# A change to a kernel

A Trainium2 kernel in Tile. Each change is traced through the code before it is run; then its result is given, and at the end why.

## The reference

~~~python
import numpy as np
def setup_inputs():
    num_nodes, in_features, out_features = 4096, 64, 64
    num_edges = 50000
    n_heads = 4
    return {
        "x": np.random.randn(num_nodes, in_features).astype(np.float32),
        "edge_index": np.random.randint(0, num_nodes, (2, num_edges)).astype(np.int32),
        "weight": np.random.randn(n_heads, in_features, out_features).astype(np.float32) * 0.02,
        "att_src": np.random.randn(n_heads, out_features).astype(np.float32) * 0.02,
        "att_dst": np.random.randn(n_heads, out_features).astype(np.float32) * 0.02,
    }
def reference(x: np.ndarray, edge_index: np.ndarray, weight: np.ndarray,
              att_src: np.ndarray, att_dst: np.ndarray) -> np.ndarray:
    num_nodes, in_features = x.shape
    n_heads, _, out_features = weight.shape
    x_proj = np.zeros((n_heads, num_nodes, out_features), dtype=np.float32)
    for h in range(n_heads):
        x_proj[h] = x @ weight[h]
    src_nodes = edge_index[0]
    dst_nodes = edge_index[1]
    num_edges = len(src_nodes)
    edge_scores = np.zeros((n_heads, num_edges), dtype=np.float32)
    for h in range(n_heads):
        src_att = np.sum(x_proj[h, src_nodes] * att_src[h], axis=-1)
        dst_att = np.sum(x_proj[h, dst_nodes] * att_dst[h], axis=-1)
        edge_scores[h] = src_att + dst_att
    edge_scores = np.where(edge_scores > 0, edge_scores, 0.2 * edge_scores)
    output = np.zeros((n_heads, num_nodes, out_features), dtype=np.float32)
    for h in range(n_heads):
        for i in range(num_edges):
            dst = dst_nodes[i]
            src = src_nodes[i]
            output[h, dst] += np.exp(edge_scores[h, i]) * x_proj[h, src]
    for h in range(n_heads):
        for dst in range(num_nodes):
            edges_to_dst = np.where(dst_nodes == dst)[0]
            if len(edges_to_dst) > 0:
                total = np.sum(np.exp(edge_scores[h, edges_to_dst]))
                output[h, dst] /= (total + 1e-8)
    return output.transpose(1, 0, 2).reshape(num_nodes, -1).astype(np.float32)
import numpy as _np_drawn
_drawn = setup_inputs
def setup_inputs():
    _np_drawn.random.seed(189195722)
    return _drawn()
~~~

## The kernel

This version passes the check below.

~~~python
import dataclasses
from contextlib import ExitStack
import numpy as np
import concourse.bass as bass
import concourse.tile as tile
from concourse import mybir
from concourse._compat import with_exitstack
from concourse.masks import make_identity
P = 128
ALPHA = 0.2
F32 = mybir.dt.float32
BF16 = mybir.dt.bfloat16
I32 = mybir.dt.int32
OP = mybir.AluOpType
ACTF = mybir.ActivationFunctionType
AX = mybir.AxisListType.X
PSUM = bass.MemoryType.PSUM
L = 512
RUN = 8
NR = P // RUN
RL = RUN * L
W1 = 256
W2 = 128
BD = 125
KPAD = float(1 << 24)
def av(a, off, *dims):
    return dataclasses.replace(a, offset=a.offset + off, ap=[list(a.ap[0])] + [list(d) for d in dims])
@with_exitstack
def kernel_body(ctx: ExitStack, tc: tile.TileContext, x: bass.AP, edge_index: bass.AP,
                         weight: bass.AP, att_src: bass.AP, att_dst: bass.AP, out: bass.AP):
    nc = tc.nc
    V, S, G, T = nc.vector, nc.scalar, nc.gpsimd, nc.tensor
    N, Din = x.shape
    H, _, Dout = weight.shape
    E = edge_index.shape[1]
    NB = N // P
    ND = -(-N // BD)
    NI = -(-ND // 8)
    SG = N // NR
    C = H * Dout
    CW = C + H
    XC = Din + 2 * H
    assert (N, Din, H, Dout) == (4096, 64, 4, 64)
    E0, rem = divmod(E, P)
    EL = E0 + (rem > 0)
    assert EL <= L
    t64 = edge_index.tensor
    ei = dataclasses.replace(t64, shape=[t64.shape[0], t64.shape[1], 2], dtype=I32).ap()
    skey1 = nc.dram_tensor("gat_sorted1", (1, P * L + W1), F32).ap()
    skey2 = nc.dram_tensor("gat_sorted2", (1, P * L + W2), I32).ap()
    bin_dram = nc.dram_tensor("gat_bins", (8 * NI, 2, NR, W2), BF16).ap()
    cst = ctx.enter_context(tc.tile_pool(name="cst", bufs=1))
    order = ExitStack()
    order.enter_context(tc.manual_schedule())
    eS = cst.tile([P, EL, 2], I32)
    eD = cst.tile([P, EL, 2], I32)
    EH = EL // 2
    for e in (slice(0, EH), slice(EH, E0)):
        for t, k, eng in ((eS, 0, nc.sync), (eD, 1, nc.scalar)):
            eng.dma_start(out=t[:, e, :], in_=ei[k, 0:P * E0, :].rearrange("(p e) c -> p e c", p=P)[:, e, :])
    if rem:
        r0 = rem // 32 * 32
        V.memset(eS[r0:P, E0, :], N)
        V.memset(eD[r0:P, E0, :], 0)
        for t, k, eng in ((eS, 0, nc.sync), (eD, 1, nc.scalar)):
            eng.dma_start(out=t[0:rem, E0, :], in_=ei[k, P * E0:E, :])
    pidx = cst.tile([P, 1], I32)
    G.iota(pidx[:], pattern=[[1, 1]], base=0, channel_multiplier=1)
    io = cst.tile([P, P], I32)
    G.iota(io[:], pattern=[[1, P]], base=0, channel_multiplier=0)
    ident = cst.tile([P, P], F32)
    make_identity(nc, ident[:])
    def bits(name, shift, mask):
        i = cst.tile([P, 1], I32, name=f"{name}_i")
        f = cst.tile([P, 1], F32, name=f"{name}_f")
        V.tensor_scalar(out=i[:], in0=pidx[:], scalar1=shift, scalar2=mask, op0=OP.logical_shift_right,
                        op1=OP.bitwise_and)
        G.tensor_copy(out=f[:], in_=i[:])
        return f
    sj = []
    for j in range(3):
        f = bits(f"b{j}", j, 1)
        G.tensor_scalar(out=f[:], in0=f[:], scalar1=-2.0, scalar2=1.0, op0=OP.mult, op1=OP.add)
        sj.append(f)
    sig = cst.tile([P, 1], F32)
    G.tensor_tensor(out=sig[:], in0=sj[0][:], in1=sj[1][:], op=OP.mult)
    G.tensor_tensor(out=sig[:], in0=sig[:], in1=sj[2][:], op=OP.mult)
    ioF = cst.tile([P, P], F32)
    V.tensor_copy(out=ioF[:], in_=io[:])
    nb1 = cst.tile([P, NR + 1], F32)
    V.tensor_scalar(out=nb1[:], in0=ioF[:, 0:NR + 1], scalar1=-float(SG), scalar2=0.5, op0=OP.mult, op1=OP.add)
    p8 = bits("p8", 3, 15)
    p16 = bits("p16", 4, 7)
    pm16 = bits("pm16", 0, 15)
    pm8 = bits("pm8", 0, 7)
    eps = cst.tile([P, H], BF16)
    one = cst.tile([P, P], BF16)
    nil = cst.tile([P, H], BF16)
    G.memset(one[:], 1.0)
    for t in (eps, nil):
        G.memset(t[:], 0.0)
    left = np.float32(1e-8)
    for i in range(3):
        term = left.astype(mybir.dt.np(BF16))
        G.memset(eps[32 * i:32 * i + 1, :], float(term))
        left = left - term.astype(np.float32)
    goff = cst.tile([P, 1], F32)
    G.tensor_scalar(out=goff[:], in0=p8[:], scalar1=-float(SG * N), scalar2=None, op0=OP.mult)
    nb2 = cst.tile([P, ND + 1], F32)
    G.tensor_scalar(out=nb2[:], in0=ioF[:, 0:ND + 1], scalar1=-float(BD * SG), scalar2=-float(N * SG), op0=OP.mult,
                    op1=OP.max)
    G.tensor_scalar(out=nb2[:], in0=nb2[:], scalar1=0.5, scalar2=None, op0=OP.add)
    pF = cst.tile([P, 2], F32)
    G.tensor_copy(out=pF[:, 0:1], in_=pidx[:])
    G.tensor_scalar(out=pF[:, 1:2], in0=pF[:, 0:1], scalar1=float(P), scalar2=None, op0=OP.add)
    off1 = cst.tile([P, 2], F32)
    for i in range(2):
        G.tensor_scalar(out=off1[:, i:i + 1], in0=pm8[:], scalar1=float(RL), scalar2=float(8 * i * RL),
                        op0=OP.mult, op1=OP.add)
    off2 = cst.tile([P, 1], F32)
    G.tensor_scalar(out=off2[:], in0=pm16[:], scalar1=float(RL), scalar2=None, op0=OP.mult)
    boff = cst.tile([P, NI], F32)
    pg = cst.tile([P, 1], F32)
    G.tensor_scalar(out=pg[:], in0=pm16[:], scalar1=-float(N), scalar2=None, op0=OP.mult)
    for i in range(NI):
        G.tensor_scalar(out=boff[:, i:i + 1], in0=p16[:], scalar1=-float(BD), scalar2=-float(8 * i * BD),
                        op0=OP.mult, op1=OP.add)
        G.tensor_tensor(out=boff[:, i:i + 1], in0=boff[:, i:i + 1], in1=pg[:], op=OP.add)
    m16 = cst.tile([P, 16], F32)
    G.tensor_scalar(out=m16[:], in0=ioF[:, 0:16], scalar1=p8[:, 0:1], scalar2=None, op0=OP.is_equal)
    m8 = cst.tile([P, 8], F32)
    G.tensor_scalar(out=m8[:], in0=ioF[:, 0:8], scalar1=p16[:, 0:1], scalar2=None, op0=OP.is_equal)
    sel1 = cst.tile([P, 2, P], F32)
    for i in range(2):
        G.tensor_scalar(out=sel1[:, i, :], in0=av(ioF[:], 8 * i, [0, 16], [1, 8]), scalar1=p8[:, 0:1], scalar2=None,
                        op0=OP.is_equal)
    sel2 = cst.tile([P, P], F32)
    G.tensor_scalar(out=sel2[:], in0=av(ioF[:], 0, [0, 8], [1, 16]), scalar1=p8[:, 0:1], scalar2=None,
                    op0=OP.is_equal)
    pad = cst.tile([1, W1], F32)
    G.memset(pad[:], KPAD)
    nc.gpsimd.dma_start(out=skey1[0:1, P * L:P * L + W1], in_=pad[:])
    padi = cst.tile([1, W2], I32)
    G.tensor_copy(out=padi[:], in_=pad[:, 0:W2])
    nc.gpsimd.dma_start(out=skey2[0:1, P * L:P * L + W2], in_=padi[:])
    identb = cst.tile([P, P], BF16)
    xa = cst.tile([P, NB, XC], BF16)
    AB = P + 2 * H
    adb = cst.tile([P, ND, AB], BF16)
    Wbd = cst.tile([P, 2, P], F32)
    ws1 = cst.tile([P, 2], F32)
    we1 = cst.tile([P, 2], F32)
    ws2 = cst.tile([P, NI], F32)
    we2 = cst.tile([P, NI], F32)
    most = cst.tile([1, 2], I32)
    class Sorter:
        def __init__(self, pool, first):
            self.a = [first, pool.tile([P, L], F32, name="sA"), pool.tile([P, L], F32, name="sB")]
            self.cur = 0
            self.y = pool.tile([P, L], F32, name="sY")
            self.z = pool.tile([P, L], F32, name="sZ")
        def step(self):
            s = self.a[self.cur]
            self.cur = 2 if self.cur == 1 else 1
            return s, self.a[self.cur]
        def flip(self, k, width=L):
            s, d = self.step()
            h = 1 << (k - 1)
            n = width >> k
            V.tensor_tensor(out=av(d[:], 0, [2 * h, n], [1, h]), in0=av(s[:], 0, [2 * h, n], [1, h]),
                            in1=av(s[:], 2 * h - 1, [2 * h, n], [-1, h]), op=OP.min)
            V.tensor_tensor(out=av(d[:], h, [2 * h, n], [1, h]), in0=av(s[:], h, [2 * h, n], [1, h]),
                            in1=av(s[:], h - 1, [2 * h, n], [-1, h]), op=OP.max)
        def half(self, j, width=L, to=None):
            s, d = self.step()
            d = to or d
            h = 1 << j
            n = width >> (j + 1)
            for o, op in ((0, OP.min), (h, OP.max)):
                V.tensor_tensor(out=av(d[:], o, [2 * h, n], [1, h]), in0=av(s[:], 0, [2 * h, n], [1, h]),
                                in1=av(s[:], h, [2 * h, n], [1, h]), op=op)
        def opposed(self, j):
            s, d = self.step()
            h = 1 << j
            n = L >> (j + 1)
            for o, op in ((0, OP.min), (h, OP.max)):
                V.scalar_tensor_tensor(out=av(d[:], o, [2 * h, n], [1, h]), in0=av(s[:], h, [2 * h, n], [1, h]),
                                       scalar=-1.0, in1=av(s[:], 0, [2 * h, n], [1, h]), op0=OP.mult, op1=op)
        def rows(self, first, n=L):
            w8 = -(-n // 8) * 8
            w128 = n // 128 * 128 if n % 128 <= 8 else L
            for k in range(first, 10):
                w = w8 if k <= 3 else w128 if k <= 7 else L
                self.flip(k, w)
                for j in range(k - 2, -1, -1):
                    self.half(j, w if k <= 7 or j > 6 else w128 if j > 2 else w8)
                if k == 3:
                    kept = self.cur
                if k == 7 and first <= 3:
                    assert self.cur == kept
        def turn(self):
            s, d = self.step()
            V.transpose(out=d[:], in_=s[:])
        def runs(self, to=None):
            s, d = self.step()
            V.stream_shuffle(out=self.z[:], in_=s[:], mask=[p ^ 1 for p in range(32)])
            V.tensor_scalar(out=self.y[:], in0=s[:], scalar1=sig[:, 0:1], scalar2=None, op0=OP.mult)
            V.scalar_tensor_tensor(out=d[:], in0=av(self.z[:], L - 1, [-1, L]), scalar=sig[:, 0:1], in1=self.y[:],
                                   op0=OP.mult, op1=OP.min)
            s, d = self.step()
            V.tensor_scalar(out=d[:], in0=s[:], scalar1=sj[0][:, 0:1], scalar2=None, op0=OP.mult)
            for j in range(8, -1, -1):
                self.half(j)
            for m in range(1, 3):
                self.turn()
                self.opposed(m)
                for j in range(m - 1, -1, -1):
                    self.half(j)
                self.turn()
                for j in range(8, -1, -1):
                    self.half(j, to=to if m == 2 and j == 0 else None)
            return to or self.a[self.cur]
    def store(skey, t):
        nc.sync.dma_start(out=skey[0, 0:P * L].rearrange("(p e) -> p e", p=P), in_=t[:])
    def below(pool, v, n, nbnd, nt, room):
        sgn = pool.tile([P, room + 1], F32, name="sgn")
        G.memset(sgn[:, 0:1], float(n))
        junk = pool.tile([P, n], F32, name="junk")
        for b in range(1, nt + 1):
            S.activation(out=junk[:], in_=v, func=ACTF.Sign, bias=nbnd[:, b:b + 1], scale=1.0,
                         accum_out=sgn[:, b:b + 1])
        if room > nt:
            S.copy(out=sgn[:, nt + 1:room + 1], in_=av(sgn[:], nt, [0, room - nt]))
        return sgn
    def bounds(pool, pp, sgn, nt, n, sels, off, mask, nk, ws, we):
        ni = ws.shape[1] // len(sels)
        for i, sel in enumerate(sels):
            ps = pp.tile([P, nt + 1], F32, name=f"cnt_ps{i}")
            T.matmul(out=ps[:], lhsT=sel, rhs=sgn[:], start=True, stop=True)
            cnt = pool.tile([P, nt + 1], F32, name=f"cnt{i}")
            V.tensor_scalar(out=cnt[:], in0=ps[:], scalar1=-0.5, scalar2=RUN * n / 2, op0=OP.mult, op1=OP.add)
            for o, t in ((0, ws), (1, we)):
                pick = pool.tile([P, ni, nk], F32, name=f"pick{i}{o}")
                V.tensor_tensor(out=pick[:], in0=av(cnt[:], o, [nk, ni], [1, nk]),
                                in1=av(mask[:], 0, [0, ni], [1, nk]), op=OP.mult)
                V.tensor_reduce(out=t[:, i * ni:(i + 1) * ni], in_=pick[:], axis=AX, op=OP.add)
                V.tensor_tensor(out=t[:, i * ni:(i + 1) * ni], in0=t[:, i * ni:(i + 1) * ni],
                                in1=av(off[:], i, [0, ni]), op=OP.add)
    def longest(pool, pp, ws, we, k):
        mx = pool.tile([P, ws.shape[1]], F32, name=f"mx{k}")
        V.tensor_tensor(out=mx[:], in0=we[:], in1=ws[:], op=OP.subtract)
        mx1 = pool.tile([P, 1], F32, name=f"mxr{k}")
        V.tensor_reduce(out=mx1[:], in_=mx[:], axis=AX, op=OP.max)
        mx_ps = pp.tile([1, P], F32, name=f"mx_ps{k}")
        T.transpose(out=mx_ps[:], in_=mx1[:], identity=ident[:])
        V.tensor_reduce(out=most[:, k:k + 1], in_=mx_ps[:], axis=AX, op=OP.max)
    def room(k, n):
        return nc.values_load(most[0:1, k:k + 1], min_val=0, max_val=RUN * n,
                              skip_runtime_bounds_check_because="a count of a run's edges")
    def fetch(pool, skey, start, n, to, what):
        w = start.shape[1]
        wi = pool.tile([P, w], I32, name=f"wi{what}")
        V.tensor_copy(out=wi[:], in_=start)
        for i in range(w):
            G.indirect_dma_start(out=to[:, i * n:(i + 1) * n], out_offset=None, in_=skey[:, :],
                                 in_offset=bass.IndirectOffsetOnAxis(ap=wi[:, i:i + 1], axis=1))
    def group(pool, pp, start):
        raw = pool.tile([P, L], F32, name="raw")
        fetch(pool, skey1, start, W1, raw, 1)
        kr = pool.tile([P, L], F32, name="kr")
        S.activation(out=kr[:], in_=raw[:], func=ACTF.Identity, bias=goff[:, 0:1])
        sgn = below(pool, kr[:], L, nb2, ND, 8 * NI)
        so = Sorter(pool, raw)
        so.rows(9)
        ki = pool.tile([P, L], I32, name="ki")
        store(skey2, so.runs(ki))
        bounds(pool, pp, sgn, 8 * NI, L, [sel2[:]], off2, m8, 8, ws2, we2)
    def tables(pr, pps, pp1):
        S.copy(out=identb[:], in_=ident[:])
        xf = pr.tile([P, NB, Din], F32)
        nc.scalar.dma_start(out=xf[:], in_=x.rearrange("(b p) d -> p b d", p=P))
        wS = pr.tile([Din, H, Dout], F32)
        nc.scalar.dma_start(out=wS[:], in_=weight.rearrange("h c o -> c h o"))
        attbd = pr.tile([P, 2, 4], F32)
        G.memset(attbd[:], 0.0)
        for h in range(H):
            for k, a in enumerate((att_src, att_dst)):
                nc.gpsimd.dma_start(out=attbd[(h % 2) * 64:(h % 2) * 64 + 64, h // 2, 2 * k + h % 2:2 * k + h % 2 + 1],
                                    in_=a[h:h + 1, :].rearrange("a o -> o a"))
        G.memset(Wbd[:], 0.0)
        for h in range(H):
            hh = h % 2
            nc.gpsimd.dma_start(out=Wbd[hh * 64:hh * 64 + 64, h // 2, hh * 64:hh * 64 + 64], in_=weight[h, :, :])
        uv = pr.tile([Din, 2, H], F32)
        for i in range(2):
            ps = pps.tile([P, Din], F32, tag="pp")
            T.transpose(out=ps[:], in_=wS[:, 2 * i:2 * i + 2, :], identity=ident[0:Din, 0:Din])
            wT = pr.tile([P, Din], F32, name=f"wT{i}")
            S.copy(out=wT[:], in_=ps[:])
            ps2 = pps.tile([Din, 4], F32, tag="pp")
            T.matmul(out=ps2[:], lhsT=wT[:], rhs=attbd[:, i, :], start=True, stop=True)
            S.copy(out=uv[:, :, 2 * i:2 * i + 2], in_=av(ps2[:], 0, [2, 2], [1, 2]))
        S.copy(out=xa[:, :, 2 * H:XC], in_=xf[:])
        xT = pr.tile([Din, ND * BD + P - BD], F32)
        G.memset(xT[:, N:], 0.0)
        for q in range(NB // 4):
            ps = pps.tile([Din, 4, P], F32, tag="pp")
            for i in range(4):
                T.transpose(out=ps[:, i, :], in_=xf[:, 4 * q + i, :], identity=ident[:])
            S.copy(out=xT[:, 4 * q * P:4 * (q + 1) * P], in_=ps[:])
        for k, (n, step, to) in enumerate(((NB, P, xa[:, :, 0:2 * H]), (ND, BD, adb[:, :, P:AB]))):
            ps = pp1.tile([P, n, H], F32, name=f"at_ps{k}")
            for b in range(n):
                T.matmul(out=ps[:, b, :], lhsT=xT[:, b * step:b * step + P], rhs=uv[:, k, :], start=(b == 0), stop=True,
                         skip_group_check=True)
            S.copy(out=to[:, :, 0:H], in_=ps[:])
            S.mul(out=to[:, :, H:2 * H], in_=ps[:], mul=ALPHA)
        S.copy(out=adb[:, :, 0:P], in_=av(identb[:], 0, [0, ND], [1, P]))
    NT = NR
    AW = 2 * BD + H
    class Windows:
        def __init__(self, pool, start):
            self.win = pool.tile([P, NI, W2], I32, name="win")
            self.t = pool.tile([P, NI, 2, W2], I32, name="t")
            self.tb = pool.tile([P, NI, 2, W2], BF16, name="tb")
            fetch(pool, skey2, start, W2, self.win[:].rearrange("p i e -> p (i e)"), 2)
        def unpack(self, i, *engs):
            t, tb = self.t[:, i], self.tb[:, i]
            V.tensor_scalar(out=t[:, 1, :], in0=self.win[:, i, :], scalar1=SG - 1, scalar2=None, op0=OP.bitwise_and)
            V.tensor_scalar(out=t[:, 0, :], in0=self.win[:, i, :], scalar1=8, scalar2=None,
                            op0=OP.logical_shift_right)
            (S.copy if i == 0 else V.tensor_copy)(out=tb[:, 1, :], in_=t[:, 1, :])
            V.tensor_scalar(out=tb[:, 0, :], in0=t[:, 0, :], scalar1=boff[:, i:i + 1], scalar2=None, op0=OP.add)
            for k, eng in enumerate(engs):
                eng.dma_start(out=dataclasses.replace(bin_dram[8 * i, k], ap=[[2 * NR * W2, 8], [W2, NR], [1, W2]]),
                              in_=self.tb[:, i, k, :])
    CH = ((0, 6), (6, 6), (12, 4))
    S0 = P + 2 * H
    XW = 208
    PW = 256
    class Blocks:
        def __init__(self, ctx, sink):
            pool = lambda **kw: ctx.enter_context(tc.tile_pool(**kw))
            self.bcp = pool(name="bc", bufs=4)
            self.bp = pool(name="blk", bufs=2)
            self.psx = pool(name="ps_x", bufs=2, space=PSUM)
            self.psa = pool(name="ps_a", bufs=1, space=PSUM)
            self.sink = sink
            self.bc, self.oh, self.ex, self.xs, self.wv, self.val = ({} for _ in range(6))
        def load(self, b):
            if b < ND:
                t = self.bcp.tile([P, 2, NT * W2], BF16, name="bc")
                nc.sync.dma_start(out=t[:], in_=dataclasses.replace(bin_dram[b], ap=[[0, P], [NT * W2, 2],
                                                                                    [1, NT * W2]]))
                self.bc[b] = t
        def spread(self, b, tb):
            bc = self.bc[b] = self.bcp.tile([P, 2, NT * W2], BF16, name="bc")
            for c, (t0, n) in enumerate(CH):
                ps = self.psx.tile([P, CH[0][1], PW], F32, name="ps")
                for i in range(n):
                    T.matmul(out=ps[:, i, :], lhsT=av(identb[:], b * NT + t0 + i, [0, P]), rhs=tb, start=(i % 2 == 0),
                             stop=True, skip_group_check=True)
                (S.copy if c < 2 else V.tensor_copy)(out=av(bc[:], t0 * W2, [W2, n], [NT * W2, 2], [1, W2]),
                                                     in_=av(ps[:], 0, [PW, n], [W2, 2], [1, W2]))
                if c == 1:
                    self.onehot(b, *CH[0])
            for c in (1, 2):
                self.onehot(b, *CH[c])
        def onehot(self, b, t0=0, nt=NT, halves=(0, 1)):
            if b >= ND:
                return
            if t0 == 0 and halves[0] == 0:
                self.oh[b] = self.bp.tile([P, 3, NT * W2], BF16, name="oh")
            oh, bc = self.oh[b], self.bc[b]
            e = slice(t0 * W2, (t0 + nt) * W2)
            for i in halves:
                if i == 0:
                    V.tensor_scalar(out=oh[:, 0:2, e], in0=bc[:, :, e], scalar1=pF[:, 0:1], scalar2=None,
                                    op0=OP.is_equal)
                else:
                    V.tensor_scalar(out=oh[:, 2, e], in0=bc[:, 1, e], scalar1=pF[:, 1:2], scalar2=None,
                                    op0=OP.is_equal)
        def gather(self, b, c):
            if b >= ND:
                return
            oh = self.oh[b]
            if c == 0:
                self.ex[b] = self.bp.tile([P, 2, H, NT, 2], BF16, name="ex")
                self.xs[b] = self.bp.tile([P, NT, XW], BF16, name="xs")
            ex, xs = self.ex[b], self.xs[b]
            t0, n = CH[c]
            ps = self.psx.tile([P, CH[0][1], PW], F32, name="ps")
            for i in range(n):
                t = t0 + i
                e = slice(t * W2, (t + 1) * W2)
                T.matmul(out=ps[:, i, P:P + XC], lhsT=oh[:, 1, e], rhs=xa[:, 2 * t, :], start=(i % 2 == 0), stop=False,
                         skip_group_check=True)
                T.matmul(out=ps[:, i, 0:S0], lhsT=oh[:, 0, e], rhs=adb[:, b, :], start=False, stop=False,
                         skip_group_check=True)
            for i in range(n):
                t = t0 + i
                T.matmul(out=ps[:, i, P:P + XC], lhsT=oh[:, 2, t * W2:(t + 1) * W2], rhs=xa[:, 2 * t + 1, :],
                         start=False, stop=True, skip_group_check=True)
            S.activation(out=av(ex[:], 2 * t0, [2, n], [2 * NT, 2 * H], [1, 2]),
                         in_=av(ps[:], P, [PW, n], [1, 2 * H], [0, 2]), func=ACTF.Exp)
            S.copy(out=xs[:, t0:t0 + n, 0:P + XC], in_=ps[:, 0:n, 0:P + XC])
            if c == len(CH) - 1:
                self.oh.pop(b), self.bc.pop(b)
        def weights(self, b):
            if b >= ND:
                return
            ex = self.ex.pop(b)
            wv = self.bp.tile([P, H, NT, 2], BF16, name="wv")
            V.tensor_tensor(out=wv[:], in0=ex[:, 0], in1=ex[:, 1], op=OP.max)
            self.wv[b] = wv
        def values(self, b, parts=1):
            xs, wv = self.xs[b], self.wv[b]
            val = self.bp.tile([P, NT, C], BF16, name="val")
            n = H // parts
            for h in range(0, H, n):
                V.tensor_tensor(out=av(val[:], h * Dout, [Dout, n], [C, NT], [1, Din]),
                                in0=av(xs[:], S0, [0, n], [XW, NT], [1, Din]),
                                in1=av(wv[:], h * 2 * NT, [2, n * NT], [0, Din // 2], [1, 2]), op=OP.mult)
            self.val[b] = val
        def sums(self, b, k):
            xs = self.xs[b]
            if k < 0:
                self.acc = self.psa.tile([P, AW], F32, name="acc")
                wv = self.wv.pop(b)
                T.matmul(out=self.acc[:, 2 * BD:AW], lhsT=one[:], rhs=self.sink.first[:], start=True, stop=False,
                         skip_group_check=True)
                for t in range(NT):
                    T.matmul(out=self.acc[:, 2 * BD:AW], lhsT=xs[:, t, 0:P],
                             rhs=av(wv[:], 2 * t, [2 * NT, H]), start=False, stop=(t == NT - 1), skip_group_check=True)
                return
            val = self.val[b]
            for t in range(NT):
                T.matmul(out=self.acc[:, k * BD:(k + 1) * BD], lhsT=val[:, t, k * P:(k + 1) * P],
                         rhs=xs[:, t, 0:BD], start=False, stop=(t == NT - 1), skip_group_check=True)
            if k == 1:
                self.val.pop(b), self.xs.pop(b)
                self.sink.take(b, self.acc[:])
        def run(self, also={}):
            for c in range(len(CH)):
                self.gather(0, c)
            self.onehot(1)
            self.weights(0)
            for b in range(ND):
                self.load(b + 4)
                self.values(b, 2 if b == ND - 1 else 1)
                self.gather(b + 1, 0)
                if b:
                    self.sink.project(b - 1)
                self.sums(b, -1)
                self.gather(b + 1, 1)
                self.gather(b + 1, 2)
                pair = b and b % 2 == 0
                if pair:
                    self.sink.invert(2)
                self.onehot(b + 2, halves=(0,))
                self.weights(b + 1)
                self.onehot(b + 2, halves=(1,))
                if pair:
                    self.sink.give(b - 2, 2)
                self.sums(b, 0)
                self.sums(b, 1)
                if b in also:
                    also[b]()
            self.sink.project(ND - 1)
            n = 2 - ND % 2
            self.sink.invert(n)
            self.sink.give(ND - n, n)
    class Finish:
        def __init__(self, ctx):
            self.first = eps
            self.fp = ctx.enter_context(tc.tile_pool(name="fin", bufs=2))
            self.psf = ctx.enter_context(tc.tile_pool(name="ps_f", bufs=1, space=PSUM))
        def take(self, b, acc):
            if b % 2 == 0:
                self.aT = self.fp.tile([P, 2, AW], F32, name="aT")
                self.pf = self.psf.tile([P, 2, C], F32, name="pf")
            S.copy(out=self.aT[:, b % 2, :], in_=acc)
        def project(self, b):
            for k in range(2):
                T.matmul(out=self.pf[:, b % 2, k * P:(k + 1) * P], lhsT=self.aT[:, b % 2, k * BD:k * BD + P],
                         rhs=Wbd[:, k, :], start=(b % 2 == 0 and k == 0), stop=True, skip_group_check=True)
        def invert(self, n):
            self.inv = self.fp.tile([P, 2, H], F32, name="inv")
            V.reciprocal(out=self.inv[0:BD, 0:n], in_=self.aT[0:BD, 0:n, 2 * BD:AW])
        def give(self, b, n):
            res = self.fp.tile([P, 2, H, Dout], F32, name="res")
            V.tensor_tensor(out=res[0:BD, 0:n], in0=av(self.pf[0:BD], 0, [Dout, n * H], [1, Dout]),
                            in1=av(self.inv[0:BD], 0, [1, n * H], [0, Dout]), op=OP.mult)
            for i in range(n):
                m = min(BD, N - (b + i) * BD)
                nc.sync.dma_start(out=out[(b + i) * BD:(b + i) * BD + m, :],
                                  in_=res[0:m, i].rearrange("p h o -> p (h o)"))
    class Total:
        def __init__(self, total):
            self.first = nil
            self.total = total
        def take(self, b, acc):
            V.tensor_tensor(out=self.total[:, b, :], in0=acc, in1=self.total[:, b, :], op=OP.add)
        def project(self, b):
            pass
        def invert(self, n):
            pass
        def give(self, b, n):
            pass
    def advance(pool, ws, we, w, what):
        n = ws.shape[1]
        at = pool.tile([P, n], F32, name=f"at{what}")
        gone = pool.tile([P, n], F32, name=f"gone{what}")
        V.tensor_tensor(out=gone[:], in0=ws[:], in1=we[:], op=OP.is_ge)
        V.tensor_scalar(out=at[:], in0=ws[:], scalar1=-1.0, scalar2=float(P * L), op0=OP.mult, op1=OP.add)
        V.tensor_tensor(out=at[:], in0=at[:], in1=gone[:], op=OP.mult)
        V.tensor_tensor(out=at[:], in0=at[:], in1=ws[:], op=OP.add)
        V.tensor_scalar(out=ws[:], in0=ws[:], scalar1=float(w), scalar2=None, op0=OP.add)
        return at
    with tc.tile_pool(name="sort1", bufs=1) as so1, tc.tile_pool(name="pre", bufs=1) as pr, \
            tc.tile_pool(name="pps", bufs=2, space=PSUM) as pps, \
            tc.tile_pool(name="pp1", bufs=1, space=PSUM) as pp1:
        sli = so1.tile([P, EL], I32)
        tF = so1.tile([P, EL], F32)
        uF = so1.tile([P, EL], F32)
        key = so1.tile([P, L], F32)
        so = Sorter(so1, key)
        for t in (key, so.a[2]):
            V.memset(t[:, EL:L], KPAD)
        sgn = below(so1, av(eS[:], 0, [2, EL]), EL, nb1, NR, NR)
        for e, n in ((0, EH), (EH, EL - EH)):
            src = av(eS[:], 2 * e, [2, n])
            dst = av(eD[:], 2 * e, [2, n])
            c = slice(e, e + n)
            V.tensor_scalar(out=sli[:, c], in0=src, scalar1=SG - 1, scalar2=None, op0=OP.bitwise_and)
            V.tensor_scalar(out=tF[:, c], in0=sli[:, c], scalar1=1.0 - N, scalar2=None, op0=OP.mult)
            V.scalar_tensor_tensor(out=uF[:, c], in0=dst, scalar=float(SG), in1=tF[:, c], op0=OP.mult, op1=OP.add)
            V.scalar_tensor_tensor(out=key[:, c], in0=src, scalar=float(N), in1=uF[:, c], op0=OP.mult, op1=OP.add)
        tables(pr, pps, pp1)
        so.rows(1, EL)
        store(skey1, so.runs())
        bounds(so1, pp1, sgn, NR, EL, [sel1[:, 0, :], sel1[:, 1, :]], off1, m16, NR, ws1, we1)
    with tc.tile_pool(name="sort2", bufs=1) as so2, tc.tile_pool(name="pp2", bufs=1, space=PSUM) as pp2:
        group(so2, pp2, ws1[:])
        win = Windows(cst, ws2[:])
        longest(so2, pp2, ws1, we1, 0)
        longest(so2, pp2, ws2, we2, 1)
        n1, n2 = room(0, EL), room(1, L)
        warm = pp2.tile([P, L], F32, name="warm")
        for i in range(6):
            T.matmul(out=warm[:], lhsT=identb[:], rhs=adb[:, 0:4, 0:P], start=True, stop=True)
    with ExitStack() as st:
        blocks = Blocks(st, Finish(st))
        win.unpack(0, nc.sync, nc.scalar)
        for b in range(1, 4):
            blocks.load(b)
        for i in range(1, 4):
            win.unpack(i, nc.sync, nc.sync)
        blocks.spread(0, win.tb[:, 0])
        blocks.run({i - 3: lambda i=i: win.unpack(i, nc.sync, nc.sync) for i in range(4, NI)})
    order.close()
    with tc.If((n1 > W1) | (n2 > W2)):
        with tc.tile_pool(name="all", bufs=1) as al:
            total = al.tile([P, ND, AW], F32)
            V.memset(total[:], 0.0)
            with tc.For_i(0, n1, W1):
                at1 = advance(al, ws1, we1, W1, 1)
                with tc.tile_pool(name="sort3", bufs=1) as so3, tc.tile_pool(name="pp3", bufs=1, space=PSUM) as pp3:
                    group(so3, pp3, at1[:])
                    longest(so3, pp3, ws2, we2, 1)
                m2 = room(1, L)
                with tc.For_i(0, m2, W2):
                    with ExitStack() as st:
                        win = Windows(st.enter_context(tc.tile_pool(name="win", bufs=1)), advance(al, ws2, we2, W2, 2)[:])
                        for i in range(NI):
                            win.unpack(i, nc.sync, nc.scalar)
                        blocks = Blocks(st, Total(total))
                        for b in range(4):
                            blocks.load(b)
                        blocks.onehot(0)
                        blocks.run()
            with ExitStack() as st:
                V.tensor_scalar(out=total[:, :, 2 * BD:AW], in0=total[:, :, 2 * BD:AW], scalar1=1e-8, scalar2=None,
                                op0=OP.add)
                fin = Finish(st)
                for b in range(ND):
                    fin.take(b, total[:, b, :])
                    fin.project(b)
                    if b % 2 or b == ND - 1:
                        fin.invert(b % 2 + 1)
                        fin.give(b - b % 2, b % 2 + 1)
_INS = ['x', 'edge_index', 'weight', 'att_src', 'att_dst']
_OUTS = [((4096, 256), 'float32')]
def kernel(**inputs):
    import numpy as _np
    import concourse.bacc as _bacc
    import concourse.tile as _tile
    from concourse import mybir as _mybir
    from concourse.bass_utils import run_bass_kernel_spmd as _run
    nc = _bacc.Bacc("TRN2", target_bir_lowering=False, num_devices=1)
    arrays, args = {}, []
    for name in _INS:
        a = _np.ascontiguousarray(inputs[name])
        if a.dtype.kind in "iu":
            a = a.astype(_np.int64)
        arrays[f"in_{name}_dram"] = a
        args.append(nc.dram_tensor(f"in_{name}_dram", a.shape, _mybir.dt.from_np(a.dtype), kind="ExternalInput").ap())
    for i, (shape, dtype) in enumerate(_OUTS):
        dt = _mybir.dt.from_np(_np.dtype(dtype))
        args.append(nc.dram_tensor(f"out_{i}_dram", shape, dt, kind="ExternalOutput").ap())
    with _tile.TileContext(nc) as tc:
        kernel_body(tc, *args)
    r = _run(nc, [arrays], core_ids=[0])
    got = tuple(r.results[0][f"out_{i}_dram"] for i in range(len(_OUTS)))
    return got[0]
~~~

## The check

Each version is built for the chip and then run in the instruction-level simulator with its race detector on. The run must end, and the outputs must be finite and agree with the reference within bounds. A version can fail by a data race, a semaphore race, a deadlock, NaN or inf, wrong values, a read of memory that it has not written, or a refusal by the build. The simulator fills memory that was never written with NaN and refuses most reads of bytes that still belong to an earlier tile. Tile gives a tile its slot at its first write; tiles of one tag take their slots in the order in which the code first writes them, while other ready work may be reordered; a deadlock over slots is found when the kernel is built.

## Change 1, to the kernel above

~~~diff
--- before.py
+++ after.py
@@ -424,22 +424,31 @@
             self.val[b] = val
         def sums(self, b, k):
             xs = self.xs[b]
+            apart = b == ND - 1 and self.sink.apart
             if k < 0:
                 self.acc = self.psa.tile([P, AW], F32, name="acc")
+                self.to = [self.acc[:, i * BD:(i + 1) * BD] for i in range(2)]
+                if apart:
+                    self.to = [self.psx.tile([P, CH[0][1], PW], F32, name="ps")[:, 0, 0:BD] for i in range(2)]
                 wv = self.wv.pop(b)
                 T.matmul(out=self.acc[:, 2 * BD:AW], lhsT=one[:], rhs=self.sink.first[:], start=True, stop=False,
                          skip_group_check=True)
                 for t in range(NT):
                     T.matmul(out=self.acc[:, 2 * BD:AW], lhsT=xs[:, t, 0:P],
                              rhs=av(wv[:], 2 * t, [2 * NT, H]), start=False, stop=(t == NT - 1), skip_group_check=True)
+                if apart:
+                    self.sink.take(b, self.acc[:, 2 * BD:AW], 2 * BD)
                 return
             val = self.val[b]
             for t in range(NT):
-                T.matmul(out=self.acc[:, k * BD:(k + 1) * BD], lhsT=val[:, t, k * P:(k + 1) * P],
-                         rhs=xs[:, t, 0:BD], start=False, stop=(t == NT - 1), skip_group_check=True)
+                T.matmul(out=self.to[k], lhsT=val[:, t, k * P:(k + 1) * P], rhs=xs[:, t, 0:BD],
+                         start=apart and t == 0, stop=(t == NT - 1), skip_group_check=True)
+            if apart:
+                self.sink.take(b, self.to[k], k * BD)
+            elif k == 1:
+                self.sink.take(b, self.acc[:])
             if k == 1:
                 self.val.pop(b), self.xs.pop(b)
-                self.sink.take(b, self.acc[:])
         def run(self, also={}):
             for c in range(len(CH)):
                 self.gather(0, c)
@@ -456,7 +465,7 @@
                 self.gather(b + 1, 2)
                 pair = b and b % 2 == 0
                 if pair:
-                    self.sink.invert(2)
+                    self.sink.invert(b - 2, 2)
                 self.onehot(b + 2, halves=(0,))
                 self.weights(b + 1)
                 self.onehot(b + 2, halves=(1,))
@@ -468,44 +477,50 @@
                     also[b]()
             self.sink.project(ND - 1)
             n = 2 - ND % 2
-            self.sink.invert(n)
-            self.sink.give(ND - n, n)
+            self.sink.invert(ND - n, n)
+            self.sink.give(ND - n, n, 2)
     class Finish:
         def __init__(self, ctx):
             self.first = eps
+            self.apart = True
+            self.aT, self.pf = {}, {}
             self.fp = ctx.enter_context(tc.tile_pool(name="fin", bufs=2))
             self.psf = ctx.enter_context(tc.tile_pool(name="ps_f", bufs=1, space=PSUM))
-        def take(self, b, acc):
-            if b % 2 == 0:
-                self.aT = self.fp.tile([P, 2, AW], F32, name="aT")
-                self.pf = self.psf.tile([P, 2, C], F32, name="pf")
-            S.copy(out=self.aT[:, b % 2, :], in_=acc)
+        def take(self, b, acc, at=0):
+            if b % 2 == 0 and acc.shape[-1] != BD:
+                self.aT[b // 2] = self.fp.tile([P, 2, AW], F32, name="aT")
+                self.pf[b // 2] = self.psf.tile([P, 2, C], F32, name="pf")
+            S.copy(out=self.aT[b // 2][:, b % 2, at:at + acc.shape[-1]], in_=acc)
         def project(self, b):
             for k in range(2):
-                T.matmul(out=self.pf[:, b % 2, k * P:(k + 1) * P], lhsT=self.aT[:, b % 2, k * BD:k * BD + P],
+                T.matmul(out=self.pf[b // 2][:, b % 2, k * P:(k + 1) * P], lhsT=self.aT[b // 2][:, b % 2, k * BD:k * BD + P],
                          rhs=Wbd[:, k, :], start=(b % 2 == 0 and k == 0), stop=True, skip_group_check=True)
-        def invert(self, n):
+        def invert(self, b, n):
             self.inv = self.fp.tile([P, 2, H], F32, name="inv")
-            V.reciprocal(out=self.inv[0:BD, 0:n], in_=self.aT[0:BD, 0:n, 2 * BD:AW])
-        def give(self, b, n):
+            V.reciprocal(out=self.inv[0:BD, 0:n], in_=self.aT[b // 2][0:BD, 0:n, 2 * BD:AW])
+        def give(self, b, n, parts=1):
             res = self.fp.tile([P, 2, H, Dout], F32, name="res")
-            V.tensor_tensor(out=res[0:BD, 0:n], in0=av(self.pf[0:BD], 0, [Dout, n * H], [1, Dout]),
-                            in1=av(self.inv[0:BD], 0, [1, n * H], [0, Dout]), op=OP.mult)
-            for i in range(n):
-                m = min(BD, N - (b + i) * BD)
-                nc.sync.dma_start(out=out[(b + i) * BD:(b + i) * BD + m, :],
-                                  in_=res[0:m, i].rearrange("p h o -> p (h o)"))
+            nh = H // parts
+            for k, eng in zip(range(parts), (nc.sync, nc.scalar)):
+                h = slice(k * nh, (k + 1) * nh)
+                V.tensor_tensor(out=res[0:BD, 0:n, h], in0=av(self.pf[b // 2][0:BD], k * nh * Dout, [C, n], [Dout, nh], [1, Dout]),
+                                in1=av(self.inv[0:BD], k * nh, [H, n], [1, nh], [0, Dout]), op=OP.mult)
+                for i in range(n):
+                    m = min(BD, N - (b + i) * BD)
+                    eng.dma_start(out=out[(b + i) * BD:(b + i) * BD + m, k * nh * Dout:(k + 1) * nh * Dout],
+                                  in_=res[0:m, i, h].rearrange("p h o -> p (h o)"))
     class Total:
         def __init__(self, total):
             self.first = nil
+            self.apart = False
             self.total = total
         def take(self, b, acc):
             V.tensor_tensor(out=self.total[:, b, :], in0=acc, in1=self.total[:, b, :], op=OP.add)
         def project(self, b):
             pass
-        def invert(self, n):
+        def invert(self, b, n):
             pass
-        def give(self, b, n):
+        def give(self, b, n, parts=1):
             pass
     def advance(pool, ws, we, w, what):
         n = ws.shape[1]
@@ -587,7 +602,7 @@
                     fin.take(b, total[:, b, :])
                     fin.project(b)
                     if b % 2 or b == ND - 1:
-                        fin.invert(b % 2 + 1)
+                        fin.invert(b - b % 2, b % 2 + 1)
                         fin.give(b - b % 2, b % 2 + 1)
 _INS = ['x', 'edge_index', 'weight', 'att_src', 'att_dst']
 _OUTS = [((4096, 256), 'float32')]
~~~

### Trace

**Step 1, the hunks in order.**
- `sums`: adds `apart`, true for b = ND-1 with a `Finish` sink. Adds `self.to`, two column slices of `acc`, or in the apart case two new `psx` tiles with tag `ps`. The value matmuls write `self.to[k]`, with a start flag on t = 0 when apart. Three takes replace one in that block.
- `run`: `invert` gets a block number, and the final `give` gets parts = 2.
- `Finish`: `aT` and `pf` become dicts keyed b // 2, and `take` gets a column offset. `project`, `invert` and `give` index the dicts. `give` can split its heads over sync and scalar.
- `Total`: `apart = False`, with signatures matched.
- Fallback tail: `invert` gets the even block number.

**Step 2, constants.** ND = ceil(4096/125) = 33, so the last block is b = 32, which is even, alone in pair 16. At the end n = 2 - 33 % 2 = 1. AW = 254, H = 4 and C = 256. `Total.apart` is False, so `b == ND - 1 and self.sink.apart` is False throughout the fallback.

**Step 3, PSUM space and slots.** A `ps` tile is 6·256·4 = 6144 bytes, three banks, and two of them take six. `acc` is 1016 bytes, one bank. `pf` is 2·256·4 = 2048 bytes, one bank. The sum is 8 banks, as before, because the new tiles share tag `ps` and its shape. Could the two `ps` tiles starve a gather? At b = 32 the calls `gather(33, ...)` return at `if b >= ND`, so no later `ps` tile exists. Their slots come from the last two tiles of block 32's gather, whose readers are the Exp activation and the copy into `xs`. Both were issued during b = 31, and neither depends on block 32's sums. No cycle forms.

**Step 4, has_written bits.** For b = 0 to 31 the first matmul into `acc` is the `one`/`first` one with start=True. It clears the bank, and the value matmuls into `self.to[k]`, columns 0:125 or 125:250, use start=False, so their first write overwrites and later ones add. This is the same as before. For b = 32, `to[0]` lies in a fresh slot holding stale gather bits, and the flag is `start=apart and t == 0`, which is True at t = 0 and False for t = 1..15. The Trainium skill's PSUM page says such a start clears the whole 2 KiB bank over the quadrants written. Each `to[k]` is alone in its tile, so nothing else is lost. `acc` columns 250:254 live in another bank, and their group began with its own start. Column count is 125, and byte range 0:500 stays in one bank. Shapes: lhsT is 128 by 128, rhs 128 by 125, out 128 by 125.

**Step 5, which columns of `aT[16]` are written before they are read?** `sums(32, -1)` calls `take(32, acc[:, 250:254], 250)`. The width 4 is not BD, so `aT[16]` and `pf[16]` are created, and the copy fills 250:254. `sums(32, 0)` takes width 125 at 0, allocates nothing, and fills 0:125. `sums(32, 1)` fills 125:250. `project(32)` reads 0:128 and 125:253, and it is called after all three. `invert(32, 1)` reads 0:125 partitions, columns 250:254, of row 0. All are written. Blocks 0 to 31 call `take` with width 254: an even b allocates, and an odd b reuses its pair's tile. `acc` columns 0:250 of block 32 are neither written nor read.

**Step 6, the early allocation at b = 32.** `pf[16]` is created before `give(30, 2)` has read `pf[15]`, and `psf` has one buffer. Does that overlap? The slot is taken at first write, and the first write to `pf[16]` is `project(32)`, after the loop. `give(30, 2)` precedes it in code and reads `self.pf[15]` through the dict. `aT[16]` is written in `sums(32, -1)` with two buffers, so it needs `aT[14]`. Its readers are `project(28)`, `project(29)` and `invert(28, 2)` at b = 30, all earlier. `aT[15]` stays in the other slot for `invert(30, 2)`. With the old single attribute this would have picked the wrong tile, but `self.aT[b // 2]` with b = 30 gives 15. A tile's release follows its accessors, so the dicts holding old tiles do not hold slots.

**Step 7, pair indices elsewhere.** At b = 2, `invert(0, 2)` and `give(0, 2)` use pair 0, projected by `project(0)` at b = 1 and `project(1)` at b = 2. At b = 16 the pair is 14//2 = 7, blocks 14 and 15. In the fallback, odd b calls `invert(b - 1, 2)`, and b = 32 calls `invert(32, 1)`. Every caller passes the new argument.

**Step 8, `give` operands.** With parts = 1, `zip(range(1), ...)` yields sync only, and nh = 4. in0 is [256, 2], [64, 4], [1, 64], and in1 is [4, 2], [1, 4], [0, 64]. Head (i, h) pairs pf offset 256i + 64h with inv offset 4i + h, equal to the earlier merged walk. Three free dimensions are also what `values` gives the same instruction. With parts = 2 and n = 1, k = 1 starts pf at 2·64 = 128 and inv at 2, and writes res heads 2:4. Only one input is in PSUM. Both DMAs take m = min(125, 4096 - 4000) = 96 rows, columns 0:128 and 128:256. Source `res[0:m, i, h]` has two heads, 128 contiguous floats, so the halves are disjoint and complete. A plain copy from scalar is an HWDGE transfer, with no cast.

**Step 9, engines meeting in a bank.** ScalarE copies `acc` while TensorE fills `to[0]`, and copies `to[0]` while TensorE fills `to[1]`. These are three separate tiles in different banks. The second `give` half reads the `pf` bank with no TensorE work after `project(32)`. The second VectorE write to `res` covers heads the sync DMA does not read. The fallback rewrites `out` rows that the scalar queue wrote. The DMA page says queues give no order, but those are the same tracked DRAM accesses for which Tile generates the semaphores.

**Step 10, weighing.** No fault was followed to a failure. The riskiest new access is `project(32)` reading an `aT[16]` assembled by three copies, with `pf[16]` created before `pf[15]` is finished. The offset slice `at:at + acc.shape[-1]` and the lookup `self.pf[b // 2]` close it. The value accumulation into reused `ps` slots is closed by `start=apart and t == 0`. The forecast is that the version passes.

Verdict before the run: it passes the check (chance of passing: 93 in 100).

### Result

The version passed the check.

## Why change 1 passed

A near version read memory that it had not written, or went out of bounds:

~~~text
RuntimeError: Attempt to read data for sbuf tensor aT_4949 (id: 341) accessed memory that's potentially conflicting with
  - aT_4559 (line 490, id: 322)
~~~

From that version to this one (the hunks that bear on the fault; 3 others are left out):

~~~diff
--- before.py
+++ after.py
@@ -466,5 +466,5 @@
                 pair = b and b % 2 == 0
                 if pair:
-                    self.sink.invert(2)
+                    self.sink.invert(b - 2, 2)
                 self.onehot(b + 2, halves=(0,))
                 self.weights(b + 1)
@@ -484,18 +484,19 @@
             self.first = eps
             self.apart = True
+            self.aT, self.pf = {}, {}
             self.fp = ctx.enter_context(tc.tile_pool(name="fin", bufs=2))
             self.psf = ctx.enter_context(tc.tile_pool(name="ps_f", bufs=1, space=PSUM))
         def take(self, b, acc, at=0):
             if b % 2 == 0 and acc.shape[-1] != BD:
-                self.aT = self.fp.tile([P, 2, AW], F32, name="aT")
-                self.pf = self.psf.tile([P, 2, C], F32, name="pf")
-            S.copy(out=self.aT[:, b % 2, at:at + acc.shape[-1]], in_=acc)
+                self.aT[b // 2] = self.fp.tile([P, 2, AW], F32, name="aT")
+                self.pf[b // 2] = self.psf.tile([P, 2, C], F32, name="pf")
+            S.copy(out=self.aT[b // 2][:, b % 2, at:at + acc.shape[-1]], in_=acc)
         def project(self, b):
             for k in range(2):
-                T.matmul(out=self.pf[:, b % 2, k * P:(k + 1) * P], lhsT=self.aT[:, b % 2, k * BD:k * BD + P],
+                T.matmul(out=self.pf[b // 2][:, b % 2, k * P:(k + 1) * P], lhsT=self.aT[b // 2][:, b % 2, k * BD:k * BD + P],
                          rhs=Wbd[:, k, :], start=(b % 2 == 0 and k == 0), stop=True, skip_group_check=True)
-        def invert(self, n):
+        def invert(self, b, n):
             self.inv = self.fp.tile([P, 2, H], F32, name="inv")
-            V.reciprocal(out=self.inv[0:BD, 0:n], in_=self.aT[0:BD, 0:n, 2 * BD:AW])
+            V.reciprocal(out=self.inv[0:BD, 0:n], in_=self.aT[b // 2][0:BD, 0:n, 2 * BD:AW])
         def give(self, b, n, parts=1):
             res = self.fp.tile([P, 2, H, Dout], F32, name="res")
@@ -503,5 +504,5 @@
             for k, eng in zip(range(parts), (nc.sync, nc.scalar)):
                 h = slice(k * nh, (k + 1) * nh)
-                V.tensor_tensor(out=res[0:BD, 0:n, h], in0=av(self.pf[0:BD], k * nh * Dout, [C, n], [Dout, nh], [1, Dout]),
+                V.tensor_tensor(out=res[0:BD, 0:n, h], in0=av(self.pf[b // 2][0:BD], k * nh * Dout, [C, n], [Dout, nh], [1, Dout]),
                                 in1=av(self.inv[0:BD], k * nh, [H, n], [1, nh], [0, Dout]), op=OP.mult)
                 for i in range(n):
~~~

The weak place is b = 32, the last block and an even one. `self.sink.take(b, self.acc[:, 2 * BD:AW], 2 * BD)` now runs inside `sums(b, -1)`, which opens pair 16 before `run` reaches `invert` and `give` for pair 15. In the passing kernel the single `self.aT` and `self.pf` sufficed, because `take` stood in `sums(b, 1)`, after `give(b - 2, 2)`.

This version keeps both pairs by name. `invert(b - 2, 2)` reads `self.aT[b // 2]` with index 15, and `give(30, 2)` reads `self.pf[15]`. Pair 16's `aT` takes the slot of pair 14, while pair 15 stays in the other of two buffers. `pf[16]` is first written by `project(32)`, after the loop, so one buffer is enough.

The near version's `invert(2)` read the new `self.aT` at rows 0:2. Only row 0, columns 250:254, had been written. Row 1 still held bytes of an earlier tile. That fits the message, in which `aT_4949` conflicts with `aT_4559`, likely the tile of pair 14. The rule that such a read is refused comes from the check's description and the message. By the code, its `give(30, 2)` would also have used the new, unwritten `self.pf` (not run separately).

The sums in reused `ps` slots are kept right by `start=apart and t == 0`, under the PSUM page's clearing rule.

The trace in hindsight. The forecast was right. Step 6 decided it: it saw the early allocation at b = 32, said that "the old single attribute" would pick the wrong tile, and closed it with index 15. The near version's run confirms that point for `aT`. Steps 3 to 5 recount correctly: three banks per `ps` tile, eight banks in all, and columns 250:254, 0:125 and 125:250 filled before `project(32)`. Step 9 rests on Tile ordering the fallback's later writes to `out`, which is builder behaviour rather than a printed line. The pass settles the slot and operand doubts for this build in the simulator, and nothing about the chip.

To carry over. When a change moves a tile's creation earlier in a software-pipelined loop, list every use of the attribute that holds it between the new place and the old, and check that each still reaches the earlier pair's tile.
